# A change to a kernel

A Trainium2 kernel in raw Bass. Each change is traced through the code before it is run; then its result is given, and at the end why.

## The inputs

From the reference program:

~~~python
D_MODEL = 1024
BATCH = 1
SEQ = 512
DEPTH = 1
GRID_W = 64
D_CONV = 512
CONV_K = 31
NA_HEADS = 8
NA_HEAD_DIM = 64
D_NA = NA_HEADS * NA_HEAD_DIM
D_IN = 2 * D_CONV + 3 * D_NA
D_MIX = D_CONV + D_NA
WIN_H = 8
WIN_W = 16
QB = WIN_W
KBW = 2 * WIN_W
N_COL_BLOCKS = GRID_W // QB
N_EXPERTS = 32
TOP_K = 4
D_FF = D_MODEL
SWIGLU_LIMIT = 7.0
SWIGLU_ALPHA = 1.702
MOE_BLOCK = 128
EPS = 1e-5
kernel_name = "hybrid_conformer_conv_natten2d_moe_encoder"
_drawn_inputs = setup_inputs
def setup_inputs(seed: int = 0) -> dict:
    key = jax.random.key(seed)
    ks = jax.random.split(key, 22)
    def nrm(k, shape, scale):
        return jax.random.normal(k, shape, jnp.float32) * scale
    return {
        "x": nrm(ks[0], (BATCH, SEQ, D_MODEL), 1.0),
        "g_mix": 1.0 + nrm(ks[1], (DEPTH, D_MODEL), 0.02),
        "w_in": nrm(ks[2], (DEPTH, D_MODEL, D_IN), D_MODEL ** -0.5),
        "b_in": nrm(ks[3], (DEPTH, D_IN), 0.01),
        "conv_w": nrm(ks[4], (DEPTH, CONV_K, D_CONV), CONV_K ** -0.5),
        "conv_b": nrm(ks[5], (DEPTH, D_CONV), 0.01),
        "ln_g": 1.0 + nrm(ks[6], (DEPTH, D_CONV), 0.02),
        "ln_b": nrm(ks[7], (DEPTH, D_CONV), 0.01),
        "rpb": nrm(ks[8], (DEPTH, NA_HEADS, 2 * WIN_H - 1, 2 * WIN_W - 1), 0.02),
        "w_out": nrm(ks[9], (DEPTH, D_MIX, D_MODEL), D_MIX ** -0.5),
        "b_out": nrm(ks[10], (DEPTH, D_MODEL), 0.01),
        "g_ffn": 1.0 + nrm(ks[11], (DEPTH, D_MODEL), 0.02),
        "w_router": nrm(ks[12], (DEPTH, D_MODEL, N_EXPERTS), D_MODEL ** -0.5),
        "b_router": nrm(ks[13], (DEPTH, N_EXPERTS), 0.01),
        "w_gate": nrm(ks[14], (DEPTH, N_EXPERTS, D_MODEL, D_FF), D_MODEL ** -0.5),
        "b_gate": nrm(ks[15], (DEPTH, N_EXPERTS, D_FF), 0.01),
        "w_up": nrm(ks[16], (DEPTH, N_EXPERTS, D_MODEL, D_FF), D_MODEL ** -0.5),
        "b_up": nrm(ks[17], (DEPTH, N_EXPERTS, D_FF), 0.01),
        "w_down": nrm(ks[18], (DEPTH, N_EXPERTS, D_FF, D_MODEL), D_FF ** -0.5),
        "b_down": nrm(ks[19], (DEPTH, N_EXPERTS, D_MODEL), 0.01),
        "g_final": 1.0 + nrm(ks[20], (D_MODEL,), 0.02),
    }
def setup_inputs(seed=0):
    import zlib
    import numpy as np
    out = dict(_drawn_inputs(seed))
    spreads = {}
    factors = {'ln_b': 4.794,
     'rpb': 4.608,
     'b_gate': 8.0,
     'b_up': 8.0,
     'b_down': 8.0,
     'g_final': 8.702,
     'b_in': 2.667}
    for name, (base, spread) in spreads.items():
        noise = np.random.default_rng([zlib.crc32(name.encode()), seed]).standard_normal(out[name].shape)
        drawn = base * np.exp(spread * noise) if base else spread * noise
        out[name] = __import__('jax').numpy.asarray(drawn.astype(out[name].dtype))
    for name, factor in factors.items():
        out[name] = (out[name] * factor).astype(out[name].dtype)
    return out
~~~

## The kernel

This version passes the check below. Parts that the changes do not touch are left out, as marked.

~~~python
import numpy as np
import concourse.bass as bass
from concourse import mybir
from contextlib import ExitStack
F32 = mybir.dt.float32
F32R = mybir.dt.float32r
BF16 = mybir.dt.bfloat16
I32 = mybir.dt.int32
U32 = mybir.dt.uint32
ALU = mybir.AluOpType
ACT = mybir.ActivationFunctionType
AX = mybir.AxisListType
P = 128
SEQ, D_MODEL = 512, 1024
GRID_W, N_ROWS = 64, 8
QB = 16
NQ = GRID_W // QB
D_CONV, CONV_K = 512, 31
PAD = CONV_K // 2
HEADS, HEAD_DIM = 8, 64
WIN_H, WIN_W = 8, 16
N_EXPERTS, TOP_K, D_FF = 32, 4, 1024
# ... lines 23 to 27 left out
HALF = D_MODEL // 2
# ... lines 29 to 31 left out
CAP = 128
SMALL = CAP // 2
NO_TOKEN = 2 * SEQ
EXTRA = (SEQ - 1) // CAP
MAX_OVERFLOW = (SEQ * TOP_K - 1) // CAP
N_BLOCKS = N_EXPERTS + MAX_OVERFLOW
LATE = N_EXPERTS - 2
COLS = N_BLOCKS + 2 - N_BLOCKS % 2
# ... lines 40 to 50 left out
def encoder_kernel(nc, x, g_mix, w_in, b_in, conv_w, conv_b, ln_g, ln_b, rpb, w_out, b_out,
# ... lines 52 to 54 left out
    with ctx:
        def sem(name):
            return ctx.enter_context(nc.semaphore(name))
        rpb_pad = nc.dram_tensor("rpb_pad", [QB, HEADS * RPB_H + 1, RPB_PITCH], F32, kind="Internal").ap()
        xn2_rows = nc.dram_tensor("xn2_rows", [SEQ, D_MODEL], F32, kind="Internal").ap()
        y_rows = nc.dram_tensor("y_rows", [N_BLOCKS * CAP, D_MODEL], F32, kind="Internal").ap()
        free = [-(-nc.sbuf_base // 64) * 64]
        def area(name, shape, dt=F32):
            at = free[0]
            size = int(np.prod(shape[1:])) * (2 if dt == BF16 else 4)
            free[0] = at + -(-size // 128) * 128 if name == "area_u" else at + -(-size // 32) * 32
            return nc.alloc_sbuf_tensor_at(name, shape, dt, offset=at), at
        def sb(name, shape, dt=F32):
            return area(name, shape, dt)[0]
        def over(name, at, word, shape, dt=F32R):
            return nc.alloc_sbuf_tensor_at(name, shape, dt, offset=at + 4 * word)
        h = sb("h", [P, NQ, D_MODEL])
        ring, ring_at = area("ring", [P, UNITS, KD * HALF])
        area_a, a_at = area("area_a", [P, 4096])
        area_q, q_at = area("area_q", [P, 2048])
        area_k, k_at = area("area_k", [P, 2048])
        area_v, v_at = area("area_v", [P, 2048])
        area_u, u_at = area("area_u", [P, CC * (SEQ + 2 * PAD)])
        area_m, m_at = area("area_m", [P, 4096])
        area_t, t_at = area("area_t", [P, HEADS * 384])
# ... lines 80 to 83 left out
        bias_gu = over("bias_gu", v_at, 1024, [P, D_MODEL])
# ... lines 85 to 91 left out
        xS = over("xS", k_at, 0, [P, KD, 2, SMALL])
        hS = over("hS", m_at, 2048, [P, KD, 2, SMALL])
        bias_u = over("bias_u", t_at, 1024, [P, D_MODEL])
        fold_d = over("fold_d", m_at, 1024, [SMALL, D_MODEL])
        gate_rows = over("gate_rows", q_at, 512, [P, NQ, P])
        gate_cols = over("gate_cols", v_at, 128, [P, NQ, P])
# ... lines 98 to 103 left out
        blk_1h = over("blk_1h", t_at, NJ * CAP, [P, NJ, COLS + 4])
        iota_i = over("iota_i", m_at, 1024, [P, 384], I32)
        iota_u = area_m[:, 1408:1792]
        before = area_m[:, 1792:1920]
# ... lines 108 to 112 left out
        q0_high = over("q0_high", v_at, 1024, [P, KD, P])
        q_high = over("q_high", ring_at, 1 * 4096, [P, 4, KD, P])
        k_high = over("k_high", ring_at, 2 * 4096, [P, 4, KD, P])
        v_high = over("v_high", ring_at, 3 * 4096, [P, KD, HALF])
        win_low = [over(f"win_low{i}", ring_at, i * 4096, [P, KD, HALF]) for i in range(1, 6)]
        wout_low = [over(f"wout_low{i}", ring_at, p * 4096, [P, KD, HALF]) for i, p in enumerate((6, 1))]
        wout_high = [over(f"wout_high{i}", ring_at, p * 4096, [P, KD, HALF]) for i, p in enumerate((2, 3))]
# ... lines 120 to 134 left out
        v_sb = area_v[:, :].rearrange("p (n f) -> p n f", n=NQ)
        u_pad = area_u[:, :].rearrange("p (c t) -> p c t", c=CC)
        mixedT = area_m[:, 0:2048].rearrange("p (k t) -> p k t", k=CC)
        xn_tile = area_q[:, :].rearrange("p (b d) -> p b d", b=2)
        gmix_row = area_k[:, 0:1024]
        zeros = area_t[:, 2112:2112 + HALF]
        sg = area_v[:, 0:1024].rearrange("p (b t) -> p b t", b=2)
        stage = area_m[:, 0:1024].rearrange("p (s q) -> p s q", s=8)
        raw_bias = area_m[:, 2048:3072].rearrange("p (b t) -> p b t", b=2)
        mask = area_m[:, 3072:3072 + 768]
        sq = area_u[:, 0:2048].rearrange("p (b t) -> p b t", b=CC)
        ln_rs = area_a[:, 1024:1536]
        convT_out = [area_u[:, 512 * c:512 * (c + 1)] for c in range(CC)]
        T_mid = area_t[:, 0:2048].rearrange("p (h t) -> p h t", h=HEADS)
        v_mix = area_t[:, 2048:3072].rearrange("p (n f) -> p n f", n=2)
# ... lines 150 to 152 left out
        PT_sb = area_a[:, 0:512].rearrange("p (b t) -> p b t", b=2)
        O_sb = area_a[:, 512:1024]
        wr = area_t[:, 2048:2304].rearrange("p (k e) -> p k e", k=KD)
        br_row = area_t[:, 2304:2336]
        xn2 = area_a[:, :].rearrange("p (n d) -> p n d", n=NQ)
        xn2T = [a[:, :].rearrange("p (b k t) -> p b k t", b=2, k=KD) for a in (area_q, area_k)]
        gffn_row = area_v[:, 0:1024]
        gfin_row = area_a[:, 0:1024]
        down_stage = area_a[:, 0:1024]
# ... lines 162 to 164 left out
        ROW_BUFS, ROW_SEMS = len(row_buf), 6
        y_sb = area_m[:, 1024:2048]
        bias_stage = area_m[:, 3072:4096]
        g_silu = area_t[0:CAP, 0:1024]
# ... lines 169 to 175 left out
        junk_norm = [area_t[:, 0:1024], area_t[:, 1024:2048]]
        junk = area_t[:, 0:1024]
        y_tok = ring[:, :, :].rearrange("p s f -> p (s f)").rearrange("p (i d) -> p i d", d=D_MODEL)
        out_tile = [w_raw[10 + n // 2][:, (n % 2) * D_MODEL:(n % 2 + 1) * D_MODEL] for n in range(NQ)]
        rpb_tile = area_t[0:HEADS * RPB_H + 1, 2048:2048 + RPB_PITCH]
        neg_max, row_sum = (area_m[:, 3584 + 32 * i:3616 + 32 * i] for i in range(2))
        late_at = NJ * (CAP + COLS + 4)
        top_val = area_t[:, late_at:late_at + 32].rearrange("p (n j) -> p n j", n=NQ)
        top_idx = over("top_idx", t_at, late_at + 32, [P, NQ, 8], U32)
        chosen = over("chosen", t_at, late_at + 64, [P, NQ, N_EXPERTS], BF16)
        tok_tab = over("tok_tab", t_at, late_at + 128, [CAP, COLS], I32)
        gates = area_t[:, late_at + 128 + COLS:late_at + 144 + COLS].rearrange("p (n j) -> p n j", n=NQ)
# ... lines 188 to 193 stand in the diff
        slot_f, gate_of_rank, gate_extra = (area_t[:, 2128 + NJ * i:2128 + NJ * (i + 1)] for i in (1, 2, 3))
        earlier = area_t[:, 2128 + 4 * NJ:2128 + 4 * NJ + 64].rearrange("p (n a b) -> p n a b", n=NQ, a=TOP_K)
        picked_rank = area_t[:, 2128 + 5 * NJ + 64:2128 + 5 * NJ + 128].rearrange("p (n a b) -> p n a b", n=NQ, a=TOP_K)
        rank_j = area_t[:, 2128 + 4 * NJ + 64:2128 + 5 * NJ + 64]
        place_j, rank, first_j, extra_j, is_extra, blk, pos, tmp_j = (area_v[:, NJ * i:NJ * (i + 1)] for i in range(8))
# ... lines 199 to 203 left out
        packed_i, upper_i = (over(name, k_at, 304 + NJ * i, [P, NJ], I32) for i, name in enumerate(("packed_i", "upper_i")))
        parts_i = over("parts_i", k_at, 336, [P, 3, NJ], I32)
        counts, n_extra, first_extra = (area_q[:, 128 + 32 * i:160 + 32 * i] for i in range(3))
        ovf_exp_f = area_v[0:1, 768:768 + MAX_OVERFLOW]
        cum = area_v[:, 640:640 + 4 * N_EXPERTS].rearrange("p (b e) -> p b e", b=2)
        ident = sb("ident", [P, P])
        mean_w, mean_at = area("mean_w", [P, P])
        sel_in = over("sel_in", mean_at, 0, [P, CAP])
        shift_sel = over("shift_sel", v_at, 896, [P, P])
        is_expert = sb("is_expert", [P, N_EXPERTS])
        ones_b = sb("ones_b", [P, P], BF16)
        before_b = sb("before_b", [P, P], BF16)
        colT, col_at = area("colT", [P, 32])
        order = over("order", col_at, 0, [P, N_EXPERTS], I32)
        convT = sb("convT", [P, P])
        logits = convT[:, :].rearrange("p (n e) -> p n e", n=NQ)
        small = sb("small", [P, 24])
        bq = small[:, 0:4]
        p_int = sb("p_int", [P, 3], I32)
        c_flt = sb("c_flt", [P, 3])
        win_lo, win_hi = small[:, 12:15], small[:, 15:18]
        iota_f = sb("iota_f", [P, 128])
        thresholds, tok_id = small[:, 8:8 + EXTRA], small[:, 4:8]
        row_gate, row_tok = small[:, 0:2], small[:, 2:4]
        row_tile = small[:, 12:20].rearrange("p (b n) -> p b n", b=2)
        minus_half, eps_col, one_col = (small[:, 20 + i:21 + i] for i in range(3))
        ss = sb("ss", [P, 3 * NQ])
        ms = sb("ms", [P, 3 * NQ])
# ... lines 232 to 237 stand in the diff
        x_loaded = [sem(f"x_loaded{n}") for n in range(NQ)]
        win_loaded = [sem(f"win_loaded{i}") for i in range(5)]
        wout_loaded = [sem(f"wout_loaded{i}") for i in range(2)]
# ... lines 241 to 250 left out
        iotas_ready = sem("iotas_ready")
# ... lines 252 to 267 left out
        proj_done = sem("proj_done")
# ... lines 269 to 316 left out
        zeros_ready = sem("zeros_ready")
        overflow_ready = sem("overflow_ready")
        xg_loaded = sem("xg_loaded")
# ... lines 320 to 323 left out
        sel_in_ready = sem("sel_in_ready")
# ... lines 325 to 328 left out
        late_rows_known = sem("late_rows_known")
# ... lines 330 to 339 left out
        halves_zeroed = sem("halves_zeroed")
# ... lines 341 to 350 left out
        h_transposed = sem("h_transposed")
        hT_high_ready = sem("hT_high_ready")
# ... lines 353 to 358 stand in the diff
        extra_back = [sem(f"extra_back{n}") for n in range(NQ)]
        extra_added = sem("extra_added")
# ... lines 361 to 364 left out
        def row_bcast(ap, n, offset=0):
            return bass.AP(ap.tensor, ap.offset + offset, [[0, P], [1, n]])
# ... lines 367 to 399 left out
        def _(sp):
            for n in range(NQ):
                sp.dma_start(h[:, n, :], x_blocks[n]).then_inc(x_loaded[n], 16)
            sp.dma_start(stage[0:20, 0, :], b_in[0].rearrange("(c p) -> c p", p=P)).then_inc(stage_loaded, 16)
            sp.dma_start(stage[0:CONV_K * CC, 1, :],
                         conv_w[0].rearrange("k (c p) -> (k c) p", p=P)).then_inc(stage_loaded, 16)
            for n in range(NQ):
                sp.wait_ge(x_loaded[n], 16)
            for i, col in enumerate((1, 0, 2, 3, 4)):
                sp.dma_start(unit(1 + i), win_v[:, :, col * HALF:(col + 1) * HALF]).then_inc(win_loaded[i], 16)
            spare = y_rows[LATE * CAP:, :].rearrange("(p i) (j f) -> p (i j) f", p=CAP, f=HALF)
            sp.wait_ge(rpb_stored, 16 * QB)
            copy_size = (HEADS * RPB_H + 1) * RPB_PITCH
            for pair in range(HEADS // 2):
                if pair:
                    sp.wait_ge(tables_ready, 8 * pair)
                for r in range(N_ROWS):
                    start = (2 * pair * RPB_H + WIN_H - 1 - r) * RPB_PITCH + QB - 1
                    src = bass.AP(rpb_pad.tensor, rpb_pad.offset + start,
                                  [[copy_size - 1, QB], [RPB_H * RPB_PITCH, 2], [1, RUN]])
# ... lines 420 to 426 stand in the diff
                sp.dma_start(w_raw[i][:, :], piece_src(i, e)).then_inc(raw_piece[i], 16)
            sp.wait_ge(proj_done, 12)
            sp.dma_start(unit(1), wout_v[:, :, HALF:]).then_inc(wout_loaded[1], 16)
            sp.wait_ge(proj_done, 20)
            sp.dma_start(unit(6), wout_v[:, :, 0:HALF]).then_inc(wout_loaded[0], 16)
# ... lines 432 to 443 stand in the diff
                load(i, e)
            def expert_at(b):
                return sp.value_load(order[0:1, bass.ds(b, 1)], min_val=0, max_val=N_EXPERTS - 1)
            sp.wait_ge(order_ready, 1)
            second = expert_at(1)
            for i in range(GATE, DOWN):
                if i == UP:
                    sp.wait_ge(gate_rows_ready, 1)
                    load(10, 0)
                reload(i, second, i)
            with sp.Fori(0, N_EXPERTS - 2) as j:
# ... lines 455 to 461 left out
            for c in range(4):
                sp.wait_ge(piece_used, PIECES * (N_EXPERTS - 2) + 8 + UP + c + 1)
                sp.dma_start(w_raw[UP + c][:, :], piece_src(DOWN + c, final)).then_inc(raw_piece[UP + c], 16)
            trips = sp.value_load(n_ovf[0:1, 0:1], min_val=0, max_val=MAX_OVERFLOW)
            with sp.If(trips > 0):
                sp.wait_ge(late_added, NQ)
                with sp.Fori(0, trips) as t:
                    e = sp.value_load(ovf_exp[0:1, bass.ds(t, 1)], min_val=0, max_val=N_EXPERTS - 1)
                    for i in range(PIECES):
                        reload(i, e, EXTRA_BASE - PIECES + PIECES * t + i)
            for n in range(NQ):
                sp.wait_ge(final_ready, n + 1)
                sp.dma_start(out_blocks[n], out_tile[n]).then_inc(out_stored, 16)
            sp.wait_ge(out_stored, 16 * NQ)
        @block.gpsimd
        def _(pool):
# ... lines 478 to 486 left out
            g.affine_select(out=ident[:, :], in_=ident[:, :], compare_op=ALU.not_equal, fill=1.0,
                            base=0, pattern=[[-1, P]], channel_multiplier=1).then_inc(consts_ready, 1)
            g.affine_select(out=before, in_=before, compare_op=ALU.is_gt, fill=0.0,
                            base=0, pattern=[[1, P]], channel_multiplier=-1).then_inc(consts_ready, 1)
            g.memset(zeros, 0.0).then_inc(zeros_ready, 1)
            g.memset(rpb_tile[:, :], 0.0).then_inc(rpb_zeroed, 1)
            g.iota(iota_i[:, :], [[QB, 3], [1, QB], [0, N_ROWS]], base=0, channel_multiplier=0).then_inc(iotas_ready, 1)
            pool.wait_ge(consts_ready, 8)
            g.tensor_copy(before_b[:, :], before).then_inc(consts_ready, 1)
            g.iota(p_int[:, 0:1], [[0, 1]], base=0, channel_multiplier=1).then_inc(iotas_ready, 1)
            g.iota(iota_f[:, :], [[1, 128]], base=0, channel_multiplier=0,
                   allow_small_or_imprecise_dtypes=True).then_inc(iotas_ready, 1)
            g.iota(tok_id[:, :], [[P, NQ]], base=-NO_TOKEN, channel_multiplier=1,
                   allow_small_or_imprecise_dtypes=True).then_inc(iotas_ready, 1)
            g.iota(thresholds[:, :], [[CAP, EXTRA]], base=CAP, channel_multiplier=0,
                   allow_small_or_imprecise_dtypes=True).then_inc(iotas_ready, 1)
# ... lines 503 to 510 left out
            for n in range(NQ):
                pool.wait_ge(ss_ready, n + 1)
                rstd_of(n, ss_ready)
# ... lines 514 to 519 stand in the diff
                pool.dma_start(h[:, n, :], row_bcast(b_out, D_MODEL), accum_op=ALU.add).then_inc(bout_added, 16)
            for n in range(NQ):
                pool.wait_ge(ss2_ready, n + 1)
                rstd_of(NQ + n, ss2_ready)
            def gather(b, first_row=0):
                if not (isinstance(b, int) and b == 0):
                    g.tensor_copy(tok_now[:, :], tok_tab[:, bass.ds(b, 1)])
                    pool.drain()
                g.indirect_dma_start(out=xg[first_row:CAP, :], out_offset=None, in_=xn2_rows,
                                     in_offset=bass.IndirectOffsetOnAxis(ap=tok_now[0:CAP - first_row, 0:1], axis=0),
                                     bounds_check=SEQ - 1, oob_is_err=False).then_inc(xg_loaded, 16)
# ... lines 531 to 534 left out
            def select_in(e):
                g.tensor_copy(sel_in[:, :], is_expert[:, bass.ds(e, 1)].to_broadcast([P, CAP])).then_inc(sel_in_ready, 1)
            def select_half(e):
                g.tensor_copy(shift_sel[SMALL:, SMALL:], is_expert[SMALL:, bass.ds(e, 1)].to_broadcast([SMALL, SMALL])).then_inc(sel_in_ready, 1)
                pool.drain()
            def expert_at(b):
                return pool.value_load(order[0:1, bass.ds(b, 1)], min_val=0, max_val=N_EXPERTS - 1)
            def gather_next(b, first_row=0):
# ... lines 543 to 557 stand in the diff
            e = expert_at(1)
# ... lines 559 to 571 stand in the diff
                    pool.wait_ge(xg_transposed, N_EXPERTS)
                elif k < ROW_BUFS:
                    pool.wait_ge(piece_used, PIECES * (N_EXPERTS - 2) + 8 + GATE + (k - 1) // 2 + 1)
# ... lines 575 to 580 stand in the diff
                i = n * TOP_K + r
                g.indirect_dma_start(out=row_buf[k % ROW_BUFS], out_offset=None, in_=y_rows[0:(LATE if r else LATE - 1) * CAP, :],
                                     in_offset=bass.IndirectOffsetOnAxis(ap=slot_of_rank[:, i:i + 1], axis=0)).then_inc(rows_back[k % ROW_SEMS], 16)
            pool.wait_ge(overflow_ready, 2)
            trips = pool.value_load(n_ovf[0:1, 0:1], min_val=0, max_val=MAX_OVERFLOW)
            with pool.If(trips > 0):
                pool.wait_ge(late_added, NQ)
                gather_next(N_EXPERTS)
                with pool.Fori(0, trips) as t:
                    e = pool.value_load(ovf_exp[0:1, bass.ds(t, 1)], min_val=0, max_val=N_EXPERTS - 1)
                    pool.wait_ge(piece_used, EXTRA_BASE - PIECES + PIECES * t + UP + 1)
# ... lines 592 to 598 stand in the diff
                    g.indirect_dma_start(out=y_tok[:, i, :], out_offset=None, in_=y_rows,
                                         in_offset=bass.IndirectOffsetOnAxis(ap=slot[:, i:i + 1], axis=0)).then_inc(extra_back[i // TOP_K], 16)
            for n in range(NQ):
# ... lines 602 to 604 left out
        def _(act):
# ... lines 606 to 627 left out
            def win_high_part(g):
                loaded, high, _ = split_parts(g)
                act.wait_ge(win_loaded[4 if g >= 16 else groups[g][0] - 1], 16)
                if 4 <= g < 8:
                    act.wait_ge(proj_done, g - 3)
                elif 9 <= g < 16:
                    act.wait_ge(proj_done, 8)
                elif g >= 16:
                    act.wait_ge(proj_done, 12)
# ... lines 637 to 640 left out
            for c in range(CC):
                act.wait_ge(proj_done, 2 * c + 1)
# ... lines 643 to 650 left out
            for i in range(4):
                act.wait_ge(proj_done, 8 + i + 1)
# ... lines 653 to 658 left out
            for i in range(4):
                act.wait_ge(proj_done, 12 + i + 1)
# ... lines 661 to 667 left out
            def v_out(n):
                act.wait_ge(proj_done, 16 + n + 1)
# ... lines 670 to 679 left out
                for c in range(4):
                    s.activation(attn_high[:, c, n * P:(n + 1) * P], bank[5][:, c * P:(c + 1) * P], ACT.Identity,
                                 bias=colT[:, 16 + c:17 + c]).then_inc(attn_high_ready, 1)
# ... lines 683 to 689 stand in the diff
                exp_row(i)
            v_out(NQ - 1)
            for i in range(1, NS + 7):
# ... lines 693 to 777 left out
            act.wait_ge(xn2_transposed, 2 * NQ)
            for i in range(4):
                act.dma_start(down_stage[32 * i:32 * i + 32, :], b_down[0]).then_inc(bias_rows_loaded, 16)
# ... lines 781 to 796 stand in the diff
            def late_high_part(i, at, of):
                act.wait_ge(piece_used, at)
# ... lines 799 to 804 left out
            def silu_small(b, count):
                act.wait_ge(folded, count)
                s.activation(g_silu[SMALL:, :], pair[0][SMALL:CAP, :], ACT.Silu, scale=SWIGLU_ALPHA).then_inc(silu_done, 1)
            def turned():
                return pair[3][:, :].rearrange("p (b t) -> p b t", b=2)[:, :, 0:4 * CAP]
            def turned_small():
                return pair[3][:, :].rearrange("p (k t) -> p k t", k=KD)[:, :, SMALL:CAP]
# ... lines 812 to 823 left out
            def act_even(j, h, last=False):
                base = PIECES * j + 8
                for i in range(PIECES):
# ... lines 827 to 836 left out
                    if i == 0 and not (isinstance(j, int) and j == 0):
                        act.wait_ge(y_stored, 16 * j)
# ... lines 839 to 843 left out
                    if not last and i == UP:
                        if isinstance(j, int) and j == 0:
                            act.wait_ge(up_bias_moved, 16)
                        fold_copy(bias_gu[0:SMALL, :], pair[0], base + UP)
# ... lines 848 to 852 left out
                    if not last and i == DOWN:
                        fold_copy(bias_u[0:SMALL, :], pair[1], base + DOWN)
# ... lines 855 to 873 left out
            for i in range(DOWN):
                at = i + AHEAD
                high_part(at % DOWN, at // DOWN, at, RAW if at == DOWN else 0)
                if i == 3:
                    act.wait_ge(table_done, 2)
                    act.dma_start(bias_u[SMALL:, :].bitcast(F32), bias_gu[0:SMALL, :].bitcast(F32)).then_inc(up_bias_moved, 16)
# ... lines 880 to 891 left out
            act.wait_ge(y_stored, 16 * (LATE + 1))
# ... lines 893 to 897 left out
            trips = act.value_load(n_ovf[0:1, 0:1], min_val=0, max_val=MAX_OVERFLOW)
# ... lines 899 to 921 left out
        def _(dve):
            v = nc.vector
            dve.wait_ge(iotas_ready, 5)
# ... lines 925 to 933 left out
            v.tensor_scalar(win_lo[:, 2:3], c_flt[:, 0:1], WIN_W / 2, float(QB), ALU.add, ALU.min).then_inc(mask_step, 3)
# ... lines 935 to 971 left out
            def glu(c):
                dve.wait_ge(proj_done, 2 * c + 2)
# ... lines 974 to 997 left out
            def tables(hd):
                if hd == 0:
                    dve.wait_ge(mask_step, 15)
                    dve.wait_ge(proj_done, 8)
# ... lines 1002 to 1042 left out
            def residual(n, half):
                dve.wait_ge(wout_done, 2 * n + half + 1)
                v.tensor_tensor(h[:, n, half * HALF:(half + 1) * HALF], h[:, n, half * HALF:(half + 1) * HALF],
# ... lines 1046 to 1059 left out
            def normalise(n):
# ... lines 1061 to 1066 left out
                v.tensor_tensor(O_sb.rearrange("p (h d) -> p h d", d=HEAD_DIM),
                                bank[7][:, :].rearrange("p (h d) -> p h d", d=HEAD_DIM),
                                row_inv[:, n * HEADS:(n + 1) * HEADS].unsqueeze(2).to_broadcast([P, HEADS, HEAD_DIM]),
# ... lines 1070 to 1098 left out
            for c in range(CC):
                dve.wait_ge(conv_high_ready, c + 1)
                v.tensor_tensor(conv_low[c][:, :], convT_out[c], conv_high[:, c, :].bitcast(F32),
                                ALU.subtract).then_inc(conv_low_ready, 1)
            def norm2(n):
                dve.wait_ge(rstd_ready, NQ + n + 1)
                v.scalar_tensor_tensor(xn2[:, n, :], h[:, n, :], rstd[:, NQ + n:NQ + n + 1], gffn_row,
                                       ALU.mult, ALU.mult).then_inc(xn2_ready, 1)
            def xn2T_first(n):
                dve.wait_ge(xn2_transposed, 2 * n + 1)
                v.tensor_copy(xn2T[n // 2][:, n % 2, 0:4, :],
                              bank[2 * (n % 2)][:, :].rearrange("p (k t) -> p k t", k=4)).then_inc(xn2T_dve, 1)
# ... lines 1111 to 1161 left out
            def wide(ap, n):
                return ap.unsqueeze(2).to_broadcast([ap.shape[0], ap.shape[1], n])
            def across(ap, n):
                return ap.unsqueeze(1).to_broadcast([ap.shape[0], n, ap.shape[1]])
# ... lines 1166 to 1174 left out
            with nc.allow_low_precision(reason="zeros and ones"):
                v.tensor_reduce(chosen[:, :, :], exp_1h.rearrange("p (n j) e -> p n e j", j=TOP_K), AX.X, ALU.add).then_inc(chosen_ready, 1)
            dve.wait_ge(chosen_ready, 1)
            v.tensor_tensor(first_tok[:, :, :], chosen[:, :, 0:1].to_broadcast([P, NQ, 2]), wide(tok_id[:, :], 2), ALU.mult)
            dve.wait_ge(rank_done, 1)
            v.tensor_tensor(first_pos[:, :, :], across(iota_f[:, 0:CAP], NQ),
                            bank[0][:, 0:NQ * 32].rearrange("p (n e) -> p n e", n=NQ)[:, :, 0:1].to_broadcast([P, NQ, CAP]),
                            ALU.is_equal).then_inc(onehots_ready, 1)
            then(v.tensor_copy(counts[:, :], bank[0][:, NQ * 32:NQ * 32 + 32]))
            then(v.scalar_tensor_tensor(key, counts[:, :], float(N_EXPERTS), iota_f[:, 0:N_EXPERTS], ALU.mult, ALU.add))
# ... lines 1185 to 1188 left out
            v.tensor_scalar(tok_now[:, :], bank[1][0:CAP, 0:1], float(NO_TOKEN), None, ALU.add).then_inc(table_ready, 1)
# ... lines 1190 to 1192 left out
            then(v.tensor_scalar(not_first, n_below, 0.5, None, ALU.is_gt))
# ... lines 1194 to 1309 left out
            def limit_up_small(b, count):
                dve.wait_ge(folded, count)
                v.tensor_scalar(u_lim[SMALL:, :], pair[1][SMALL:CAP, :], SWIGLU_LIMIT + 1.0, 1.0 - SWIGLU_LIMIT,
                                ALU.min, ALU.max).then_inc(u_limited, 1)
            def hidden_small(b):
# ... lines 1315 to 1317 left out
                v.scalar_tensor_tensor(h_tok[SMALL:, :], g_silu[SMALL:, :], SILU_TOP, u_lim[SMALL:, :],
# ... lines 1319 to 1362 left out
            def order_by_rank():
                by_tile = lambda ap: ap.rearrange("p (n j) -> p n j", n=NQ)
                inner = lambda ap: by_tile(ap).unsqueeze(2).to_broadcast([P, NQ, TOP_K, TOP_K])
                outer = lambda ap: by_tile(ap).unsqueeze(3).to_broadcast([P, NQ, TOP_K, TOP_K])
                ranked(v.scalar_tensor_tensor(slot_f, blk[:, :], float(CAP), pos[:, :], ALU.mult, ALU.add))
                ranked(v.tensor_tensor(gate_extra, flat_gates, is_extra[:, :], ALU.mult))
                ranked(v.tensor_tensor(earlier, outer(place_j[:, :]), inner(place_j[:, :]), ALU.is_gt))
                ranked(v.tensor_reduce(rank_j, earlier.rearrange("p n a b -> p (n a) b"), AX.X, ALU.add))
                ranked(v.tensor_scalar(tmp_j[:, :], blk[:, :], float(LATE), None, ALU.is_lt))
                ranked(v.tensor_tensor(flat_gates, flat_gates, tmp_j[:, :], ALU.mult))
                ranked(v.tensor_tensor(slot_f, slot_f, tmp_j[:, :], ALU.mult))
            def slots_by_rank():
                by_tile = lambda ap: ap.rearrange("p (n j) -> p n j", n=NQ)
                inner = lambda ap: by_tile(ap).unsqueeze(2).to_broadcast([P, NQ, TOP_K, TOP_K])
                ranks = iota_f[:, 0:TOP_K].unsqueeze(1).unsqueeze(3).to_broadcast([P, NQ, TOP_K, TOP_K])
# ... lines 1378 to 1397 left out
            def know(ins):
                known[0] += 1
# ... lines 1400 to 1412 stand in the diff
            def add_row(k):
                r, n = row_order[k]
# ... lines 1415 to 1422 left out
            def dve_pairs(first, end):
                with dve.Fori(first, end) as jj:
                    dve_odd(2 * jj + 1)
                    dve_even(2 * jj + 2, jj + 1)
# ... lines 1427 to 1455 left out
            trips = dve.value_load(n_ovf[0:1, 0:1], min_val=0, max_val=MAX_OVERFLOW)
            with dve.If(trips > 0):
# ... lines 1458 to 1461 left out
                with dve.Fori(0, trips) as t:
# ... lines 1463 to 1487 left out
        def _(pe):
# ... lines 1489 to 1512 left out
            for g in range(16):
# ... lines 1514 to 1523 left out
                last.then_inc(proj_done, 1)
            def project_v(n):
# ... lines 1526 to 1531 left out
                last.then_inc(proj_done, 1)
# ... lines 1533 to 1686 left out
            def transpose_x(b):
                pe.wait_ge(xg_loaded, 16 * (b + 1))
# ... lines 1689 to 1698 left out
            def piece(i, at, high, low, to, opens=False):
                pe.wait_ge(low_ready, at + 1)
                for kk in range(KPP):
                    k = KPP * (i % 4) + kk
                    tok_high, tok_low = (m[:, k // 4, (k % 4) * CAP:(k % 4 + 1) * CAP] for m in (high, low))
                    for half in range(2):
                        cols = slice(kk * D_MODEL + half * HALF, kk * D_MODEL + (half + 1) * HALF)
# ... lines 1706 to 1710 left out
            def piece_small(i, at, both, to, opens=False):
                pe.wait_ge(low_ready, at + 1)
                for kk in range(KPP):
                    k = KPP * (i % 4) + kk
                    rows = both[:, k, :, :].rearrange("p a t -> p (a t)")
                    for half in range(2):
                        cols = slice(kk * D_MODEL + half * HALF, kk * D_MODEL + (half + 1) * HALF)
# ... lines 1718 to 1723 left out
            def fold(rows, to, count):
                pe.wait_ge(fold_copied, count)
                for half in range(2):
                    last = t.matmul(to[half], shift_sel[0:rows.shape[0], :], rows[:, half * HALF:(half + 1) * HALF], start=False, stop=True,
# ... lines 1728 to 1734 left out
            def add_bias(to, sel, rows):
                for half in range(2):
                    t.matmul(to[half], sel[:, :], rows[:, half * HALF:(half + 1) * HALF], start=True, stop=False)
            G_TO, U_TO, D_TO = ([bank[i][0:CAP, :], bank[i + 1][0:CAP, :]] for i in (0, 2, 4))
            def gate(b, base, turn=None, high=xT_high, low=xT_low, between=None, fold_down=None, small=False):
# ... lines 1740 to 1745 left out
                if not small:
                    add_bias(G_TO, sel_in[SMALL:, :], bias_gu[SMALL:, :])
                pe.wait_ge(xT_low_ready, b + 1)
                for i in range(4):
                    if small:
# ... lines 1751 to 1759 left out
            def up(b, base, high=xT_high, low=xT_low, between=None, fold_gate=None, small=False):
                if not (isinstance(b, int) and b == 0):
                    pe.wait_ge(u_limited, b)
                if isinstance(b, int) and b == 0:
                    add_bias(U_TO, sel_in[0:SMALL, :], bias_gu[0:SMALL, :])
                elif not small:
                    add_bias(U_TO, sel_in[SMALL:, :], bias_u[SMALL:, :])
                for i in range(4):
                    if small:
# ... lines 1769 to 1773 left out
                    if i == 1 and between is not None:
                        between()
            def down(b, base, place=DOWN, to=D_TO, turn=None, unstored=0, high=hT_high, low=hT_low, fold_up=None, small=False):
# ... lines 1777 to 1783 stand in the diff
                    if small:
                        piece_small(place + i, base + i, hS, to, opens=(i == 0))
                    else:
# ... lines 1787 to 1791 left out
            def pe_even(j, h):
                base = PIECES * j + 8
                gate(j + 1, base, turn=j, small=True, fold_down=None if isinstance(j, int) and j == 0 else 3 * h)
                up(j + 1, base + UP, small=True, fold_gate=3 * h + 1)
# ... lines 1796 to 1800 left out
            def pe_odd(j):
# ... lines 1802 to 1806 left out
                down(j, base + DOWN, small=True)
# ... lines 1808 to 1814 left out
            with pe.Fori(0, N_EXPERTS // 2 - 2) as jj:
                pe_odd(2 * jj + 1)
                pe_even(2 * jj + 2, jj + 1)
# ... lines 1818 to 1823 left out
            def open_tile(n, to):
                for half in range(2):
                    cols = slice(half * HALF, (half + 1) * HALF)
# ... lines 1827 to 1829 left out
            def close_tile(n, to):
                for half in range(2):
                    cols = slice(half * HALF, (half + 1) * HALF)
# ... lines 1833 to 1848 left out
            for n in range(NQ - 1):
                pe.wait_ge(combined, NQ + (TOP_K - 1) * (n + 1))
                for half in range(2):
                    cols = slice(half * HALF, (half + 1) * HALF)
# ... lines 1853 to 1855 left out
            trips = pe.value_load(n_ovf[0:1, 0:1], min_val=0, max_val=MAX_OVERFLOW)
            with pe.If(trips > 0):
                pe.wait_ge(late_added, NQ)
                transpose_x(N_EXPERTS)
                with pe.Fori(0, trips) as t_:
# ... lines 1861 to 1866 left out
                    down(b, base + DOWN, unstored=2)
# ... lines 1868 to 1884 left out
~~~

## The check

Each version is built for the chip and then run in the instruction-level simulator with its race detector on. The run must end, and the outputs must be finite and agree with the reference within bounds. A version can fail by a data race, a semaphore race, a deadlock, NaN or inf, wrong values, a read of memory that it has not written, or a refusal by the build. The simulator fills memory that was never written with NaN and refuses most reads of bytes that still belong to an earlier tile.

## Change 1, to the kernel above

~~~diff
--- before.py
+++ after.py
@@ -188,6 +188,9 @@
         gate_neg, gate_sum = (area_q[:, 416 + NQ * i:420 + NQ * i] for i in range(2))
         first_slot, pos_i, slot = (over(name, t_at, 2048 + NJ * i, [P, NJ], I32)
                                    for i, name in enumerate(("first_slot", "pos_i", "slot")))
+        place_tab = over("place_tab", v_at, 784, [CAP, COLS], I32)
+        place_base = area_v[:, 832:832 + COLS]
+        place_skip = area_t[0:CAP, 2320:2320 + COLS]
         ovf_exp = over("ovf_exp", t_at, 2048 + 3 * NJ, [1, MAX_OVERFLOW], I32)
         seen = area_t[0:1, 2320:2320 + MAX_OVERFLOW * N_EXPERTS].rearrange("p (b e) -> p b e", e=N_EXPERTS)
         slot_of_rank = over("slot_of_rank", t_at, 2128, [P, NJ], I32)
@@ -232,6 +235,7 @@
         rstd = sb("rstd", [P, 3 * NQ])
         row_inv = area_m[:, 3680:3712]
         tok_now = sb("tok_now", [CAP, 1], I32)
+        place_now = sb("place_now", [CAP, 1], I32)
         n_ovf = sb("n_ovf", [1, 1], I32)
         pair = [ctx.enter_context(nc.psum_tensor(f"pair{i}", [P, 1024], F32)) for i in range(4)]
         bank = [pair[i // 2][:, 512 * (i % 2):512 * (i % 2 + 1)] for i in range(8)]
@@ -353,6 +357,7 @@
         hT_low_ready = sem("hT_low_ready")
         y_ready = sem("y_ready")
         y_stored = sem("y_stored")
+        extra_stored = sem("extra_stored")
         rank_step = sem("rank_step")
         ranks_ready = sem("ranks_ready")
         rows_back = [sem(f"rows_back{k}") for k in range(ROW_SEMS)]
@@ -420,7 +425,7 @@
                     sp.dma_start(raw_bias[r::N_ROWS, :, :], src).then_inc(raw_loaded, 16)
                 if pair == 0:
                     sp.wait_ge(zeros_ready, 1)
-                    sp.dma_start(spare, zeros[0:CAP].unsqueeze(1).to_broadcast([CAP, spare.shape[1], spare.shape[2]])).then_inc(y_stored, 16)
+                    sp.dma_start(spare, zeros[0:CAP].unsqueeze(1).to_broadcast([CAP, spare.shape[1], spare.shape[2]])).then_inc(halves_zeroed, 16)
                     halves = y_rows[0:LATE * CAP, :].rearrange("(m s i) (j f) -> (i j) m s f", s=4, i=SMALL, f=HALF)[:, :, 2, :]
                     sp.dma_start(halves, zeros.unsqueeze(1).to_broadcast([P, LATE // 2, HALF])).then_inc(halves_zeroed, 16)
             def load(i, e):
@@ -432,12 +437,12 @@
             for i in range(3):
                 load(i, 0)
             sp.wait_ge(wout_done, 2 * NQ)
-            for i in range(3, 7):
+            for i in range(3, 5):
                 load(i, 0)
             sp.wait_ge(xn2_stored, 16 * NQ)
             sp.wait_ge(xn2_transposed, 2 * NQ)
             sp.wait_ge(xg_loaded, 16)
-            for i in (7, 8, 9, 11):
+            for i in (5, 6, 7, 8, 9, 11):
                 load(i, 0)
             def reload(i, e, at):
                 sp.wait_ge(piece_used, at + 1)
@@ -514,6 +519,9 @@
             pool.wait_ge(rpb_tile_loaded, 16)
             for c in range(QB):
                 pool.dma_start(rpb_pad[c], rpb_tile[:, :]).then_inc(rpb_stored, 16)
+            pool.wait_ge(zeros_ready, 1)
+            pool.dma_start(y_rows[0:1, :].rearrange("o (j f) -> o j f", f=HALF),
+                           zeros[0:1].unsqueeze(1).to_broadcast([1, 2, HALF])).then_inc(y_stored, 16)
             pool.wait_ge(xn_ready, NQ)
             pool.wait_ge(tables_ready, 4 * HEADS)
             for n in range(NQ):
@@ -543,15 +551,28 @@
                 pool.wait_ge(xg_loaded, 16 * b)
                 pool.wait_ge(xg_transposed, b)
                 gather(b, first_row)
-            def pool_pass(j, small):
+            def store_used(b, first_row):
+                pool.wait_ge(y_ready, b + 1)
+                g.tensor_copy(place_now[:, :], place_tab[:, bass.ds(b, 1)])
+                pool.drain()
+                g.indirect_dma_start(out=y_rows, out_offset=bass.IndirectOffsetOnAxis(ap=place_now[0:CAP - first_row, 0:1], axis=0),
+                                     in_=y_sb[first_row:CAP, :], in_offset=None,
+                                     bounds_check=N_BLOCKS * CAP - 1, oob_is_err=False).then_inc(y_stored, 16)
+            def pool_pass(j, odd, small, stores=True):
                 gather_next(j + 2, SMALL if small else 0)
                 e = expert_at(j + 2)
+                if odd:
+                    store_used(j - 1, 0)
                 pool.wait_ge(piece_used, PIECES * j + 8 + UP + 1)
                 pool.wait_ge(xg_loaded, 16 * (j + 3))
                 (select_half if small else select_in)(e)
+                if stores and not odd:
+                    store_used(j - 1, SMALL)
             g.memset(shift_sel[:, 0:SMALL].bitcast(F32), 0.0)
             g.tensor_copy(shift_sel[0:SMALL, SMALL:], ident[0:SMALL, 0:SMALL])
             select_in(0)
+            g.iota(place_base, [[2 * CAP, COLS // 2], [CAP + SMALL, 2]], base=0, channel_multiplier=1,
+                   allow_small_or_imprecise_dtypes=True).then_inc(iotas_ready, 1)
             pool.wait_ge(table_ready, 2)
             gather_next(1, SMALL)
             pool.wait_ge(order_ready, 1)
@@ -559,13 +580,16 @@
             pool.wait_ge(piece_used, UP + 1)
             pool.wait_ge(xg_loaded, 32)
             select_half(e)
-            with pool.Fori(0, N_EXPERTS // 2 - 2) as jj:
-                pool_pass(2 * jj, False)
-                pool_pass(2 * jj + 1, True)
-            pool_pass(N_EXPERTS - 4, False)
-            pool_pass(N_EXPERTS - 3, False)
+            pool_pass(0, odd=False, small=False, stores=False)
+            pool.wait_ge(late_rows_known, 3)
+            pool_pass(1, odd=True, small=True)
+            with pool.Fori(1, N_EXPERTS // 2 - 2) as jj:
+                pool_pass(2 * jj, odd=False, small=False)
+                pool_pass(2 * jj + 1, odd=True, small=True)
+            pool_pass(N_EXPERTS - 4, odd=False, small=False)
+            pool_pass(N_EXPERTS - 3, odd=True, small=False)
             pool.wait_ge(ranks_ready, 1)
-            pool.wait_ge(halves_zeroed, 16)
+            pool.wait_ge(halves_zeroed, 32)
             for k, (r, n) in enumerate(row_order):
                 if k == 0:
                     pool.wait_ge(y_stored, 16 * (LATE - 1 + 1))
@@ -575,6 +599,7 @@
                 else:
                     pool.wait_ge(combined, k - ROW_BUFS + 1)
                 if k == NQ:
+                    store_used(N_EXPERTS - 3, SMALL)
                     pool.wait_ge(y_stored, 16 * (LATE + 1))
                 if k >= ROW_SEMS:
                     pool.wait_ge(rows_back[k % ROW_SEMS], 16 * (k // ROW_SEMS))
@@ -592,7 +617,8 @@
                     select_in(e)
                     gather_next(t + N_EXPERTS + 1)
                 pool.wait_ge(slot_ready, 1)
-                pool.wait_ge(y_stored, 16 * (trips + LATE + 1))
+                pool.wait_ge(y_stored, 16 * (LATE + 1))
+                pool.wait_ge(extra_stored, 16 * trips)
                 g.tensor_tensor(slot[:, :], first_slot[:, :], pos_i[:, :], ALU.add).then_inc(slot_ready, 1)
                 pool.wait_ge(slot_ready, 2)
                 for i in range(NJ):
@@ -683,7 +709,7 @@
             act.wait_ge(glu_ready, 16)
             act.wait_ge(tables_ready, 1)
             act.wait_ge(y_stored, 16)
-            act.wait_ge(halves_zeroed, 16)
+            act.wait_ge(halves_zeroed, 32)
             for n in range(NQ - 1):
                 v_out(n)
             for i in range(3):
@@ -781,16 +807,16 @@
             act.wait_ge(bias_rows_loaded, 128)
             s.copy(bias_d[:, :], down_stage).then_inc(bias_high, 1)
             def rows_out(b, at, unstored=0):
-                act.wait_ge(y_stored, 16 * (b + 1 - unstored))
+                act.wait_ge(y_stored, 16 * (LATE + 1 if unstored else b + 1))
                 act.wait_ge(piece_used, at)
                 s.copy(y_sb[0:CAP, :], pair[2][0:CAP, :]).then_inc(y_ready, 1)
-                act.wait_ge(y_ready, b + 1 - unstored)
-                act.dma_start(y_rows[bass.ds(b * CAP, CAP), :], y_sb[0:CAP, :]).then_inc(y_stored, 16)
+                if unstored:
+                    act.wait_ge(y_ready, b + 1 - unstored)
+                    act.dma_start(y_rows[bass.ds(b * CAP, CAP), :], y_sb[0:CAP, :]).then_inc(extra_stored, 16)
+                    act.wait_ge(extra_stored, 16 * (b + 1 - N_EXPERTS))
             def rows_out_small(b, count):
                 act.wait_ge(folded, count)
                 s.copy(y_sb[SMALL:CAP, :], pair[2][SMALL:CAP, :]).then_inc(y_ready, 1)
-                act.wait_ge(y_ready, b + 1)
-                act.dma_start(y_rows[bass.ds(b * CAP + SMALL, SMALL), :], y_sb[SMALL:CAP, :]).then_inc(y_stored, 16)
             def fold_copy(to, of, at):
                 act.wait_ge(piece_used, at)
                 s.copy(to, of[0:SMALL, :]).then_inc(fold_copied, 1)
@@ -1400,13 +1426,19 @@
                 ins.then_inc(late_rows_known, 1)
                 dve.wait_ge(late_rows_known, known[0])
             def late_onehots():
+                table_of_blocks = bank[5][0:CAP, 0:COLS]
+                dve.wait_ge(iotas_ready, 6)
+                know(v.tensor_scalar(place_skip, table_of_blocks, -0.5, float(N_BLOCKS * CAP), ALU.is_gt, ALU.mult))
+                know(v.tensor_scalar(place_skip[0:SMALL, 1::2], table_of_blocks[SMALL:CAP, 1::2], -0.5, float(N_BLOCKS * CAP),
+                                     ALU.is_gt, ALU.mult))
+                know(v.tensor_tensor(place_tab[:, :], place_skip, place_base, ALU.add))
                 know(v.tensor_reduce(row_gate, bank[5][:, COLS:COLS + 4].rearrange("p (b s) -> p b s", b=2), AX.X, ALU.add))
             def late_rows():
                 know(v.tensor_copy(row_tok, tok_tab[:, LATE:N_EXPERTS]))
                 for n in range(NQ):
                     know(v.tensor_scalar(row_tile[:, :, n], row_tok, -float(n * P), None, ALU.add))
             def late_columns():
-                dve.wait_ge(late_rows_known, 2 + NQ)
+                dve.wait_ge(late_rows_known, 5 + NQ)
                 dve.wait_ge(piece_used, TAIL - PIECES + DOWN + 1)
                 v.tensor_tensor(late_1h[:, :, :, :].rearrange("p b n t -> p (b n) t"), across(iota_f[:, :], 2 * NQ),
                                 wide(row_tile.rearrange("p b n -> p (b n)"), P), ALU.is_equal).then_inc(late_1h_ready, 1)
@@ -1777,7 +1809,7 @@
                 pe.wait_ge(hT_low_ready, b + 1)
                 if isinstance(b, int) and b == 0:
                     pe.wait_ge(gate_cols_ready, 1)
-                    pe.wait_ge(late_rows_known, 1)
+                    pe.wait_ge(late_rows_known, 4)
                 elif to is D_TO:
                     pe.wait_ge(y_ready, b - unstored)
                 for i in range(4):
~~~

### Trace

1. The hunks in order.
- Names: `place_tab` (area_v words 784 to 831), `place_base` (832 to 879), `place_skip` (area_t 2320 to 2367), `place_now`, semaphore `extra_stored`.
- SP: the `spare` zero DMA now counts on `halves_zeroed`; pieces 5 and 6 load after the `xg_loaded` wait.
- Pool: a DMA zeroes `y_rows[0:1]` on `y_stored`; `store_used` scatters `y_sb` through `place_now`; `pool_pass` gains stores; one new iota; loop starts at 1; `halves_zeroed` wait 32; a store at `k == NQ`; overflow waits split.
- ACT: `halves_zeroed` 32; the row stores leave, except the overflow ones, on `extra_stored`.
- DVE: three `know` instructions in `late_onehots`, wait 5 + NQ. PE: `late_rows_known` 4.

2. Sizes: MAX_OVERFLOW = 2047 // 128 = 15, N_BLOCKS = 47, LATE = 30, COLS = 48, NJ = 16. In area_v, `cum` ends at 767, `ovf_exp_f` at 782, `place_tab` is 784 to 831, `place_base` 832 to 879, `shift_sel` 896 to 1023. No printed routing name overlaps. `gffn_row` covers the area earlier. The new iota follows the `shift_sel` memset on Pool, and that memset already overwrites the end of `gffn_row`, so it needs the same release. The lines holding that wait and names 199 to 203 are left out.

3. Does `place_skip` destroy anything? `blk_1h` is area_t 2048 to 2879 and covers it. It feeds the table matmuls whose result in bank 5 is what `late_onehots` reads, so those reads precede. `picked_rank` (2272 to 2335) and `seen` (2320 on, partition 0) also overlap. Their users are left out of the print. Where the `seen` computation stands is left out, so its order against `late_onehots` cannot be followed here.

4. Are the table values right? `tok_id` has base -1024, so a used slot holds at most -513 and an empty slot 0. `is_gt -0.5` times 6016 gives 6016 for empty and 0 for used. Adding `place_base` gives at least 6016 for empty slots, above `bounds_check` 6015, so they are skipped.
The iota gives 256m + p for block 2m, and 256m + 192 + p for block 2m+1, which is (2m+1)*128 + 64 + p. For odd columns the skip comes from `table_of_blocks[SMALL:CAP, 1::2]` into partitions 0 to 63. `store_used(b, SMALL)` pairs `place_now[0:64]` with `y_sb[64:128]`. That is the destination of the removed `b * CAP + SMALL` store. All values are exact in fp32 and convert to int32.

5. Are the operands legal? DVE reads one PSUM input per instruction and writes SBUF; start quadrants change only through PSUM to SBUF. Pool copies int32 SBUF to SBUF and scatters on SWDGE, the issuer of indirect DMA. Destination indices within one scatter are distinct, so the repeated-index warning of the Trainium skill's DMA page is not met.

6. `late_rows_known`: three new increments, then `row_gate` makes 4, `tok_tab` copy 5, four `row_tile` writes 9 = 5 + NQ. Pool waits 3 before `pool_pass(1)`, exactly `place_tab`. PE waits 4 before down of block 0 overwrites bank 5. `know` waits after each instruction, so the overlapping second `place_skip` write and the sum are ordered. `iotas_ready`: five before, the new one is the sixth, and DVE waits 6 before using `place_base`. Pool issues it before its `table_ready` 2 wait, so no cycle appears there.

7. `y_stored` by hand: row 0 gives 16. Pass 0 stores nothing; pass 1 stores block 0; pass 2 block 1; the loop runs j = 2 to 27 and stores 1 to 26; pass 28 stores 27; pass 29 stores 28. That totals 30*16, the wait at k = 0. At k = 4 block 29 is stored, then the wait is 31*16. Every block 0 to 29 is stored once, odd ones small, even ones full.

8. Can the moved store overtake or lag `y_sb`? `rows_out(b)` waits 16*(b+1): row 0 plus b stores. For a small block b = j-1, `act_even` waits `y_stored, 16 * j` before `fold_d`, which aliases `y_sb[0:64]`; the same wait guards `y_sb[64:128]`. `store_used` waits `y_ready, b + 1` on ACT's completed copy. Thus `place_now` is also not rewritten until the previous scatter has landed, and stores are ordered through ACT.

9. Deadlock? In odd pass 3, gather of 5 is issued, then Pool waits for `y_ready` 3 (block 2). Block 2's down belongs to pass 2 and does not need the selection Pool is about to make. In even pass 4, gather and selection come first, then store 3 waits `y_ready` 4, produced after the fold at the start of pass 4. ACT's wait 16*4 at `act_even(4)` needs store 2, issued in odd pass 3 ahead of its `piece_used` wait. In the tail, store 29 waits `y_ready` 30, from `rows_out_small(29)`. Gathers k = 0 to 3 do not hold that up. No cycle in printed lines.

10. Pieces 5 and 6 now wait for the first gather. If ACT converts piece 5 before routing work, this hangs; lines 693 to 777 are left out. Piece 7 already stood behind the same wait, and AHEAD appears to be 8. Not decided further.

11. Zeroing: `zeros` is read by three DMAs. ACT waits `y_stored` 16 and `halves_zeroed` 32 before `v_out` reuses area_t. Both increments of 32 are awaited in full. Masked slots point at row 0, which is zeroed or stored, so the gather is finite when expert 0 has no token. Other unused rows that are not zeroed stay unwritten, but slots name only used rows.

12. Gathers k = 0 to 3 may be in flight when `store_used(N_EXPERTS - 3, SMALL)` starts, with its `pool.drain()` still ahead of its scatter. Same Pool queue gives no order, per the Trainium skill's DMA page. The gathers declare `y_rows[0:29*CAP]`; the scatter declares all of `y_rows` but touches rows 29*128+64 upward. By actual bytes they are disjoint; by declared ranges they overlap, with no wait on `rows_back` but that drain between. Which the detector uses is not shown. This is the main risk.

13. Overflow: ACT's stores count on `extra_stored` (b + 1 - 32), with each one awaited before the next, and Pool waits 16*trips and 31*16. `y_ready` numbering stays b + 1 - 2. This agrees.

14. Weighing: counts, addresses and skip values agree on every traced trip. No certain fault is found. The riskiest new access is the block 29 scatter beside the rank-0 gathers; the slice `(LATE if r else LATE - 1) * CAP` keeps their real bytes apart. The forecast is a pass, with a declared-range race as the chief alternative.

Verdict before the run: it passes the check (chance of passing: 60 in 100).

### Result

The version failed with a data race.

~~~text
RaceCondition: Serialization hazard (Pool instruction with Q7 core 4 reading SBUF partitions 64-79 then Pool instruction with Q7 core 0 reading SBUF partitions 64-79): the earlier instruction completes at semaphore $236 >= 32 and engine Pool has only waited for $236 >= 16 when the current instruction issues; two Q7 cores both reading, or both writing, the same 16 SBUF partitions at the same time can corrupt data and hang the Pool engine (seen on trn2 hardware). Make the Pool engine wait for the earlier instruction's completion before it issues the current one.
Earlier instruction:
I-712 :  PL DMACopy out=[dt.float32@y_rows_set:[[1024, 6016], [1, 1024]]] in=[dt.float32@area_m_56_set+1024:[[4096, 128], [1, 1024]], dt.int32@place_now_163_set:[[1, 128], [1, 1]], R[Pool_val_6015_710]] queue=qPoolDynamic mode=Copy oob_is_err=False cce_op=AluOpType.bypass single_packet=False ant_dge_precooked=False  update:S[y_stored]+=16
Current instruction:
I-715 :  PL TensorCopy out=[dt.float32r@shift_sel_148_set+8256:[[128, 64], [1, 64]]] in=[dt.float32@is_expert_149_set:R[Pool_tmp_720][[32, 64], [0, 64]]]  update:S[sel_in_ready]++1
~~~

## Trying a fix

I-712 is the full scatter in `store_used(0, 0)`. It adds 16 to `y_stored` ($236): row 0 makes 16, this store 32. I-715 is the copy in `select_half`, issued later in `pool_pass(1, odd=True, small=True)`. The scatter reads 128 indices, core 4 taking partitions 64-79; the copy starts at partition 64, so core 0 takes 64-79. `xg_loaded` covers the gather, but nothing waits for the scatter. The odd-pass `store_used(j - 1, 0)` sets this off. Pool must wait for 16 * (b + 2), best inside `store_used`, covering every caller. The block 29 scatter lacks completion waits for rank-0 gathers, though `store_used` drains Pool before it: its declared `y_rows` overlaps theirs, so as a precaution their `rows_back` waits go before it.

~~~diff
--- before.py
+++ after.py
@@ -559,4 +559,5 @@
                                      in_=y_sb[first_row:CAP, :], in_offset=None,
                                      bounds_check=N_BLOCKS * CAP - 1, oob_is_err=False).then_inc(y_stored, 16)
+                pool.wait_ge(y_stored, 16 * (b + 2))
             def pool_pass(j, odd, small, stores=True):
                 gather_next(j + 2, SMALL if small else 0)
@@ -600,4 +601,6 @@
                     pool.wait_ge(combined, k - ROW_BUFS + 1)
                 if k == NQ:
+                    for i in range(NQ):
+                        pool.wait_ge(rows_back[i], 16)
                     store_used(N_EXPERTS - 3, SMALL)
                     pool.wait_ge(y_stored, 16 * (LATE + 1))
~~~

Each new `y_stored` wait follows the scatter it counts, and the next increment comes from Pool after it, so neither a deadlock nor a semaphore race arises there. Block 29 gives 16 * 31, as the old wait expects. The first four gathers use `rows_back[0]` to `rows_back[3]` once each, so 16 is their full count. Left-out users of `place_skip`, and the delayed pieces 5 and 6, remain the risks; a pass is likelier than not. Chance of passing: 68 in 100.

The patched version passed the check.

The run confirms that the `y_stored` wait cures the reported pair; it was not run on a chip. The `rows_back` hunk was not tested alone. Its "lacks completion waits" rests on declared ranges: the real rows are disjoint, so that order is not needed by bytes. After even stores the wait is also more than this pair needs. The patch gives up overlap of those stores with later Pool work.

## Why change 1 failed

Consecutive Pool instructions do not hold the Q7 cores against each other, by the Trainium skill's GPSIMD page; cores counted from different start partitions can thus meet. That page has a pair of cores generating descriptors, whereas the message has core 4 reading SBUF partitions 64-79. The message does not name the operand; it is taken here to be the index operand. Before the change the row store was ACT's, no Pool instruction, and `xg_loaded` covered the gather. A chip could be harmed: the shared read is a real trn2 hazard.

The trace in hindsight. Step 5 stopped short: "Pool copies int32 SBUF to SBUF and scatters on SWDGE" is true, but the step judged each instruction alone and never compared start partitions with its Pool neighbours. Steps 8 and 9 asked only about `y_sb`, `place_now` and cycles. The printed code showed that the gather had its `xg_loaded` wait before the selection copy and the scatter had none.

Step 8's ordering through ACT holds for reuse of `place_now`; it does not hold Pool before `select_half`.

Step 10's "AHEAD appears to be 8" is a wrong inference: the value of `AHEAD` is not printed, and it is 3. The patched version keeps pieces 5 and 6 behind the first gather and passed, so the hang feared there did not occur in the check. It also keeps the zeroing of row 0 that step 11 argued for.

Step 12's "Same Pool queue gives no order" is too broad: within one ring a later packet's write comes after an earlier packet's read. Nothing is ordered across the engines over which the packets may be spread.

Steps 12 and 14 put the main risk in the wrong place, at the block 29 scatter, when the failing access was the block 0 scatter in pass 1. The patched version waits for the rank-0 gathers before the block 29 scatter, so its run does not tell whether their declared overlap would have been reported.

To carry over. When a Pool instruction is added, compare the partitions that each Q7 core reads or writes, counted from the operand's start partition, with those of the Pool instructions before and after it. For an indirect DMA, include its index operand. Where different cores meet on the same 16 partitions, both reading or both writing, look between the two instructions for a wait or an explicit drain by which Pool knows that the earlier one has completed, directly or through another engine that waited for it.
